# A change to a kernel

A Trainium2 kernel in raw Bass. Each change is traced through the code before it is run; then its result is given, and at the end why.

## The inputs

From the reference program:

~~~python
D_MODEL = 1024
BATCH = 1
SEQ = 256
DEPTH = 2
GRID_W = 64
CTX_LEN = 256
N_MIXERS = 2
EXPAND = 2
E_HY = EXPAND * D_MODEL
FILTER_EMB = 33
FILTER_WIDTH = 64
DECAY_TARGET = 1e-2
FAST_DECAY_PCT = 0.3
SLOW_DECAY_PCT = 1.5
MAX_DECAY = math.log(DECAY_TARGET) / FAST_DECAY_PCT
MIN_DECAY = math.log(DECAY_TARGET) / SLOW_DECAY_PCT
HEAD_DIM = 128
N_HEADS = (EXPAND * D_MODEL) // HEAD_DIM
N_KV = N_HEADS // 4
GROUP = N_HEADS // N_KV
QD = N_HEADS * HEAD_DIM
KVD = N_KV * HEAD_DIM
ROPE_AXIS_DIM = HEAD_DIM // 2
ROPE_THETA = 10000.0
Q_BLOCK = 128
EPS = 1e-6
W_LRU = D_MODEL // 2
LRU_BLOCKS = 8
LRU_C = 8.0
CONV_K = 4
SSM_HEAD_DIM = 64
SSM_D_INNER = D_MODEL
SSM_HEADS = SSM_D_INNER // SSM_HEAD_DIM
SSM_GROUPS = 2
SSM_STATE = 128
SSM_CHUNK = 128
SSM_CONV_CH = SSM_D_INNER + 2 * SSM_GROUPS * SSM_STATE
ATTN_HEAD_DIM = 64
ATTN_Q_HEADS = (D_MODEL // 2) // ATTN_HEAD_DIM
ATTN_KV_HEADS = 2
WINDOW = 128
ATTN_BLOCK = WINDOW
IN_COLS = sum(_SEG)
PEER_HEADS = 8
def setup_inputs(seed=0):
    out = dict(first_inputs(seed))
    for name, value in second_inputs(seed + 1).items():
        if name != "x":
            out[name + "_2"] = value
    return out
def setup_inputs(seed=0):
    import zlib
    import numpy as np
    out = dict(_drawn_inputs(seed))
    spreads = {}
    factors = {'hy_conv_b': 3.066,
     'hy_fb1': 6.618,
     'hy_fb2': 5.535,
     'hy_fb3': 4.985,
     'hy_freq': 4.307,
     'at_q_g': 7.492,
     'at_k_g': 8.0,
     'rg_conv_b_2': 3.534,
     'rg_ba_2': 64.0,
     'rg_bx_2': 47.316,
     'ssm_conv_b_2': 4.157,
     'ssm_d_2': 6.722,
     'ssm_norm_g_2': 5.216,
     'attn_sinks_2': 8.0}
    for name, (base, spread) in spreads.items():
        noise = np.random.default_rng([zlib.crc32(name.encode()), seed]).standard_normal(out[name].shape)
        drawn = base * np.exp(spread * noise) if base else spread * noise
        out[name] = __import__('jax').numpy.asarray(drawn.astype(out[name].dtype))
    for name, factor in factors.items():
        out[name] = (out[name] * factor).astype(out[name].dtype)
    return out
~~~

## The kernel

This version passes the check below. Parts that the changes do not touch are left out, as marked.

~~~python
from contextlib import ExitStack
import numpy as np
import concourse.bass as bass
from concourse import mybir
ALU = mybir.AluOpType
ACT = mybir.ActivationFunctionType
AX_X = mybir.AxisListType.X
F32 = mybir.dt.float32
F32R = mybir.dt.float32r
U32 = mybir.dt.uint32
P = 128
D = 1024
T = 256
T2 = 2 * T
KT = D // P
DEPTH = 2
CHUNK = 2048
UNITS = 4
UNIT = CHUNK // UNITS
RING = 4
E_HY = 2 * D
ADA_EARLY, ADA_LATE = 8, 16
CT = E_HY // P
HEADS, KV_HEADS = 16, 4
LRU_T, XBC_T, Z_T, Q_T = 4, 12, 8, 4
SSM_HEADS, SSM_GROUPS = 16, 2
PEER_HEADS, NKEYS, TOPK = 8, 128, 16
ROWS = 2 * PEER_HEADS
TOP = 16
BLOCKS = NKEYS
EARLY, MID = 32, 8
KEPT = MID + EARLY
MAIN = BLOCKS - KEPT
ALPHA = (2 * DEPTH) ** 0.25
SPLIT_FROM = 11
# ... lines 36 to 42 stand in the diff
LAYER = [("rg_w", 16), ("rg_b", 4), ("ba", 4), ("bx", 4), ("lam", 4), ("ssm_w", 48), ("ssm_b", 12),
         ("dt_bias", 1), ("a_log", 1), ("ssm_d", 8), ("ssm_g", 8), ("ln1_g", 8), ("ln1_b", 8), ("ln2_g", 8),
         ("ln2_b", 8), ("sinks", 8)]
WIDE = [("w_dt", 128), ("keys", 256), ("rg_wax", 1024), ("amask", 2 * T)]
def columns(table):
    at, out = 0, {}
    for name, n in table:
        out[name] = (at, n)
        at += n
    return out, at
class Uses:
    def __init__(self, n):
        self.n, self.base = n, 0
    def at(self, off, i=0, per=0):
        k = self.base + off
        return k % self.n, (k // self.n + i * (per // self.n) if per else k // self.n)
def program(nc, A, out):
    ctx = ExitStack()
    with ctx:
        def sb(name, shape, dt=F32):
            return ctx.enter_context(nc.sbuf_tensor(name, shape, dt))
        def sem(name):
            return ctx.enter_context(nc.semaphore(name))
        def sems(name, n):
            return [sem(f"{name}{i}") for i in range(n)]
# ... lines 68 to 79 left out
        ident, ones, iota = C["ident"], C["ones"], C["iota"]
# ... lines 81 to 95 left out
            def take(self, *shape):
                n = int(np.prod(shape))
                ap = self.mem[:, self.at:self.at + n]
                self.at += n
                assert self.at <= ARENA, self.at
                if len(shape) == 2:
                    ap = ap.rearrange("p (a b) -> p a b", a=shape[0])
                if len(shape) == 3:
                    ap = ap.rearrange("p (a b c) -> p a b c", a=shape[0], b=shape[1])
                if len(shape) == 4:
                    ap = ap.rearrange("p (a b c d) -> p a b c d", a=shape[0], b=shape[1], c=shape[2])
                return ap
        def view(ap, a):
            return ap.rearrange("p (a b) -> p a b", a=a)
        bank = [ctx.enter_context(nc.psum_tensor(f"bank{b}", [P, 512], F32)) for b in range(8)]
        H1_R = view(arena_r("h1_r", 0, 2 * KT * T2)[:, :], 2 * KT)
        H1_HI, H1_LO = H1_R[:, 0:KT, :], H1_R[:, KT:, :]
        c1 = Carve(2 * KT * T2)
        YG_AT = c1.at
        YG = c1.take(CT, T2)
        YG_HI = H1_R
        YG_LO = view(arena_r("yg_r", YG_AT, CT * T2)[:, :], CT)
        hyc_at, hyc_n = columns(HYC)
        hyc_t = c1.take(hyc_n)
        HC = {k: hyc_t[:, a:a + m] for k, (a, m) in hyc_at.items()}
# ... lines 121 to 127 stand in the diff
        PR4_AT = c1.at
        PR4 = c1.take(4, 512)
        CX = c1.take(3, 512)
        U = c1.take(512)
        FOLD = c1.take(2, 2, P)
        ZS1 = c1.take(512)
        YT = c1.take(2, 512)
        HSIN = c1.take(T)
        LATE = c1.take(KT, 256)
        end1 = c1.at
        ADAROW = arena[:, YG_AT:YG_AT + ADA_EARLY * 256].rearrange("p (n c) -> p n c", n=ADA_EARLY)
        HF = Carve(YG_AT + 2 * 3072).take(4, T)
        keep = BLOCKS * T + 2 * UNITS * UNIT
        KEEP1 = arena[:, keep:keep + P]
        SILC = arena[:, keep + P:keep + 3 * P].rearrange("p (k s) -> p k s", s=32)
        LROW = arena[:, keep + 3 * P:keep + 5 * P]
        assert keep + 5 * P <= ARENA - VEC
        adac = KEEP1[:, 0:96].rearrange("p (l n s) -> p l n s", l=2, n=24)
        adag = KEEP1[:, 96:128].rearrange("p (l k s) -> p l k s", l=2, k=8)
        SQ1 = arena[:, 0:KT * T2].rearrange("p (k t) -> p k t", k=KT)
        RS1 = KB
        TM1 = Carve(PR4_AT).take(KT, T2)
        SQT, SQACC = TM1[:, 0:2, :], TM1[:, 2, :]
        assert PR4_AT + KT * T2 <= BLOCKS * T
# ... lines 152 to 172 left out
        OG_LO, OG_HI = view(og_r[:, 0:HEADS * T], HEADS), view(og_r[:, HEADS * T:2 * HEADS * T], HEADS)
# ... lines 174 to 196 left out
        MH_HI = view(arena_r("mh_hi", BLOCKS * T + 2 * UNITS * UNIT, KT * T)[:, :], KT)
        MH_LO = view(arena_r("mh_lo", RG_AT, KT * T)[:, :], KT)
        end3 = c3.at
        MIX_LO = view(arena_r("mix_lo", MIX_AT, 16 * T)[:, :], 16)
        MIX_HI = view(arena_r("mix_hi", PRJ_AT, 16 * T)[:, :], 16)
        YS = SQ
        XN = view(Carve().take(2 * D), 2)
# ... lines 204 to 219 left out
        IDW = arena_r("ident_r", BLOCKS * T + 2 * UNITS * UNIT, 3 * P)
# ... lines 221 to 228 left out
        NEAR = view(wide_t[:, 0:2 * P], 2)
# ... lines 230 to 252 left out
        X = view(res[:, :], KT)
        h = view(res[:, 0:KT * T], KT)
        tmp = view(res[:, KT * T:], KT)
        h_hi = view(res_r[:, KT * T:], KT)
        YQ = tmp
        h_lo2 = view(res_r[:, 0:KT * T], KT)
# ... lines 259 to 275 left out
        ada_rows = sem("ada_rows")
# ... lines 277 to 282 left out
        z_in, hyc_in = sem("z_in"), sem("hyc_in")
# ... lines 284 to 291 left out
        def wide(ap, axis, n):
            shape = list(ap.shape)
            shape.insert(axis, n)
            return ap.unsqueeze(axis).to_broadcast(shape)
# ... lines 296 to 363 left out
        def lo_quarter(v, name, i, j, q, n, buf, last):
            v.wait_ge(split_hi, n + 1)
            v.tensor_tensor(SPLIT[:, buf, 1, :], raw_quarter(name, i, j, q), SPLIT[:, buf, 0, :].bitcast(F32),
                            ALU.subtract).then_inc(split_lo, 1)
            if last:
                v.drain().then_inc(chunk_done[slot_of(name, i, j)[0]], 1)
        def split_activations(v, src, hi, lo):
# ... lines 371 to 374 left out
            for k in range(2):
                v.tensor_tensor(lo[:, k * n:(k + 1) * n, :], src[:, k * n:(k + 1) * n, :],
                                hi[:, k * n:(k + 1) * n, :].bitcast(F32), ALU.subtract)
# ... lines 378 to 385 left out
        def parts_vector(v, src, hi, lo, base):
            for q in range(UNITS):
                v.wait_ge(part_hi, base + q + 1)
                v.tensor_tensor(piece(lo, q), piece(src, q), piece(hi, q).bitcast(F32), ALU.subtract).then_inc(part_lo, 1)
# ... lines 390 to 408 left out
        def ahead(e, n, work, drain, started=False):
# ... lines 410 to 447 left out
        def ada_cols_of(pe, ap, row):
            for n in range(2):
                mm = pe.matmul(ap[:, 2 * n:2 * n + 2], row[:, n * P:(n + 1) * P], C["sel"], start=True, stop=True)
# ... lines 451 to 463 left out
        def ada_bias(v, ap, src, at, n):
            return v.tensor_tensor(ap.rearrange("p (n s) -> p n s", s=2), src.rearrange("p (n s) -> p n s", s=2),
                                   wide(V1["ada_b"][:, at:at + n], 2, 2), ALU.add)
        def ada_scale(v, l, a, b):
            v.scalar_tensor_tensor(adag[:, l, a:b], adac[:, l, 8 + a:8 + b], 1.0,
                                   wide(V1["norm_g"][:, 8 * l + a:8 * l + b], 2, 2), ALU.add, ALU.mult)
# ... lines 470 to 520 left out
        def scaled(v, p):
            q = slice(2 * p, 2 * p + 2)
            v.tensor_tensor(TM1[:, q, :], X[:, q, :], wide(RS1, 1, 2), ALU.mult)
# ... lines 524 to 530 left out
        def rms_lo(v, l, p):
            q = slice(2 * p, 2 * p + 2)
            v.wait_ge(part_hi, rms_parts(l) + p + 1)
            v.tensor_tensor(H1_LO[:, q, :], TM1[:, q, :], H1_HI[:, q, :].bitcast(F32), ALU.subtract).then_inc(part_lo, 1)
# ... lines 535 to 554 left out
        def sums_tensor(pe, half):
            for k in range(4 * half, 4 * half + 4):
                pe.wait_ge(sq_ready, k + 1)
                mm = pe.matmul(bank[3][:, :], ones, SQ1[:, k, :], start=(k == 0), stop=(k == KT - 1))
            if half:
                mm.then_inc(ss_ready, 1)
        def sums1_tensor(pe):
            pe.wait_ge(acc_ready, KT - 2)
            pe.matmul(bank[3][:, :], ones, SQACC, start=True, stop=False)
            pe.wait_ge(sq_ready, 2 * KT)
            pe.matmul(bank[3][:, :], ones, SQT[:, 1, :], start=False, stop=True).then_inc(ss_ready, 1)
# ... lines 566 to 579 left out
        def filter_tensor(pe, q):
# ... lines 581 to 584 left out
            rhs = HC["z"][0:33, :] if q == 0 else HF[0:64, 2, :]
            if q:
                pe.wait_ge(f_sin, q)
            pe.matmul(bank[4][0:64, 0:T], V1["fw"][0:rows, 64 * q:64 * q + 64], rhs,
                      start=True, stop=True).then_inc(f_mm, 1)
        def filter_vector(v, q):
            a, n = HF[0:64, 0, :], HF[0:64, 1, :]
            v.wait_ge(f_mm, q + 1)
            v.tensor_scalar(a, bank[4][0:64, 0:T], V1["fb"][0:64, q:q + 1], V1["freq"][0:64, :], ALU.add, ALU.mult)
            v.drain()
            v.tensor_scalar(n, a, 1.0 / TWO_PI, MAGIC, ALU.mult, ALU.add)
            v.drain()
            v.tensor_scalar(n, n, MAGIC, None, ALU.subtract)
            v.drain()
            v.scalar_tensor_tensor(a, n, -PI_A, a, ALU.mult, ALU.add)
            v.drain()
            v.scalar_tensor_tensor(a, n, -PI_B, a, ALU.mult, ALU.add)
            v.drain()
            v.tensor_scalar(a, a, PI_MAX, -PI_MAX, ALU.min, ALU.max).then_inc(f_arg, 1)
        def filter_scalar(act):
            for q in range(3):
                act.wait_ge(f_arg, q + 1)
                act.activation(HSIN[0:64, :] if q == 2 else HF[0:64, 2, :], HF[0:64, 0, :], ACT.Sin).then_inc(f_sin, 1)
        kf_done = sem("kf_done")
# ... lines 609 to 614 stand in the diff
        t_done = sem("t_done")
        ut_ready = sem("ut_ready")
        udft_done = sem("udft_done")
        uspec_free = sem("uspec_free")
        y_ready = sem("y_ready")
        inv_done = sem("inv_done")
        zs_ready = sem("zs_ready")
        yg_done = sem("yg_done")
        def hyena_tiles(e, head, tail, back, first=None):
            (first or head)(0, 0)
            with e.Fori(0, CT // 2 - 1) as i:
                for j in range(2):
                    tail(i, j)
                    head(i + (j + 1) // 2, (j + 1) % 2)
                    back(i, j)
            i = CT // 2 - 1
            tail(i, 0)
            head(i, 1)
            back(i, 0)
            tail(i, 1)
            back(i, 1)
        def hyena_sync(sp, w_src, dec_src, w4_src):
            with sp.Fori(0, CT // 2) as i:
                for j in range(2):
# ... lines 639 to 648 left out
                    k = (q % 2) * (UNIT // P) + m
                    if parts is not None and k % 2 == 0:
                        pe.wait_ge(part_lo, parts + k // 2 + 1)
                    w = slice(m * P, (m + 1) * P)
                    mm = mm3(pe, bank[t][:, 0:width], SPLIT[:, q, 0, w], SPLIT[:, q, 1, w], H1_HI[:, k, 0:width],
                             H1_LO[:, k, 0:width], k == 0, k == KT - 1)
                mm.then_inc(unit_used, 1)
        def wait_tile(e, name, i, j, t):
            e.wait_ge(unit_used, unit_of(name, i, UNITS * j + 2 * t + 1) + 1 + UNITS)
        def hyena_tensor(pe):
            def head(i, j, parts=None):
                c = 2 * i + j
                pe.wait_ge(kb_ready, c + 2)
                pe.wait_ge(dec_landed[j], 32 * (i + 1))
                pe.wait_ge(late_used, c + 1)
                for tt in range(2):
                    mm = pe.matmul(bank[2][:, tt * 256:(tt + 1) * 256], HSIN[0:64, tt * P:(tt + 1) * P],
                                   DEC[0:64, j, 512:], start=True, stop=True)
                mm.then_inc(kf_done, 1)
                tile_product3(pe, "hy_in", i, 2 * j, 0, T2, parts)
                tile_product3(pe, "hy_in", i, 2 * j, 1, T2)
            def tail(i, j):
                c = 2 * i + j
                pe.wait_ge(hyc_in, 16)
# ... lines 673 to 693 stand in the diff
                tile_product3(pe, "hy_in", i, 2 * j + 1, 0, T2)
                pe.wait_ge(ada_rows, ADA_EARLY + c + 1)
                ada_cols_of(pe, bank[2][:, 256:260], LROW).then_inc(ada_cols, 1)
                pe.wait_ge(u_ready, c + 1)
                pe.wait_ge(yg_done, c + 1)
                for g in range(4):
                    mm = pe.transpose(bank[5][:, g * P:(g + 1) * P], FOLD[:, g // 2, g % 2, :], ident)
                mm.then_inc(t_done, 1)
                tile_product3(pe, "hy_in", i, 2 * j + 1, 1, T2)
                pe.wait_ge(ut_ready, c + 1)
                pe.wait_ge(uspec_free, c + 1)
                for part, (m, b) in enumerate((("fre", 6), ("fim", 7))):
                    for f in range(2):
                        mm = pe.matmul(bank[b][:, f * 256:(f + 1) * 256], HC[m][:, f * P:(f + 1) * P],
                                       UT[:, part * 256:(part + 1) * 256], start=True, stop=True)
                mm.then_inc(udft_done, 1)
            def back(i, j):
                c = 2 * i + j
                pe.wait_ge(y_ready, c + 1)
                for part, m in enumerate(("ire", "iim")):
                    for s in range(2):
                        for f in range(2):
                            mm = pe.matmul(bank[5][:, (2 * part + s) * P:(2 * part + s + 1) * P],
                                           PR4[:, 2 * part, f * 256 + s * P:f * 256 + (s + 1) * P],
                                           HC[m][:, f * P:(f + 1) * P], start=(f == 0), stop=(f == 1))
                mm.then_inc(inv_done, 1)
            hyena_tiles(pe, head, tail, back, first=lambda i, j: head(i, j, rms_parts(0)))
        def hyena_scalar(act):
            act.sem_inc(kspec_ready, 1)
            def hi(i, j, part):
                for q in (2 * part, 2 * part + 1):
                    hi_quarter(act, "hy_in", i, j, q, unit_of("hy_in", i, UNITS * j + q), q)
            hi(0, 0, 1)
            with act.Fori(0, CT // 2) as i:
# ... lines 728 to 734 stand in the diff
                    act.activation(KSPEC[:, 0:3, :], view(bank[3][:, 0:3 * P], 3), ACT.Copy)
                    act.activation(KSPEC[:, 3:5, :], view(bank[4][:, 0:2 * P], 2), ACT.Copy)
                    act.activation(KNORM[:, 0:1], bank[4][:, 2 * P:2 * P + 1], ACT.Copy).then_inc(kspec_ready, 1)
                    hi(i, 2 * j + 1, 1)
                    act.wait_ge(late_done, c + 2)
                    act.activation(LROW, bank[2][:, 0:256], ACT.Copy).then_inc(ada_rows, 1)
                    act.wait_ge(t_done, c + 1)
                    act.activation(UT, bank[5][:, :], ACT.Copy).then_inc(ut_ready, 1)
                    hi(i, 2 * j + 2, 0)
                    wait_tile(act, "hy_in", i, 2 * j + 1, 1)
                    act.wait_ge(yg_done, c + 1)
                    act.activation(ZS1, bank[1][:, :], ACT.Silu).then_inc(bank_free[1], 1)
                    act.drain().then_inc(zs_ready, 1)
                    hi(i, 2 * j + 2, 1)
        def two(ap):
            return ap.rearrange("p (s t) -> p s t", s=2)
        def hyena_vector(v):
            v.sem_inc(uspec_free, 1)
            v.sem_inc(yg_done, 1)
            v.sem_inc(late_used, 1)
            conv_w = V1["conv_w"].rearrange("p (c q k) -> p c q k", c=CT, q=3)
            conv_b = V1["conv_b"].rearrange("p (c q) -> p c q", c=CT)
            def conv(c, q, src):
                o, s = two(CX[:, q, :]), two(src)
                v.tensor_scalar(o, s, conv_w[:, c, q, 1:2], conv_b[:, c, q:q + 1], ALU.mult, ALU.add)
                v.drain()
                v.scalar_tensor_tensor(o[:, :, 1:T], s[:, :, 0:T - 1], conv_w[:, c, q, 0:1], o[:, :, 1:T],
                                       ALU.mult, ALU.add)
                v.drain()
                return v.scalar_tensor_tensor(o[:, :, 0:T - 1], s[:, :, 1:T], conv_w[:, c, q, 2:3], o[:, :, 0:T - 1],
                                              ALU.mult, ALU.add)
            def lo(i, j, part):
                for q in (2 * part, 2 * part + 1):
                    lo_quarter(v, "hy_in", i, j, q, unit_of("hy_in", i, UNITS * j + q), q, q == UNITS - 1)
            lo(0, 0, 1)
            def head(i, j):
                c = 2 * i + j
                v.wait_ge(kf_done, c + 1)
                v.wait_ge(dec_landed[j], 32 * (i + 1))
                v.tensor_tensor(KB, bank[2][:, :], DEC[:, j, 0:512], ALU.mult).then_inc(kb_ready, 1)
# ... lines 775 to 785 stand in the diff
                v.tensor_tensor(U, CX[:, 0, :], CX[:, 1, :], ALU.mult)
                v.drain()
                u = two(U)
                v.tensor_tensor(FOLD[:, 0], u[:, :, 0:P], u[:, :, T - 1:P - 1:-1], ALU.add)
                v.tensor_tensor(FOLD[:, 1], u[:, :, 0:P], u[:, :, T - 1:P - 1:-1], ALU.subtract).then_inc(u_ready, 1)
            def tail(i, j):
                c = 2 * i + j
                lo(i, 2 * j + 1, 1)
                wait_tile(v, "hy_in", i, 2 * j + 1, 0)
                conv(c, 2, bank[0][:, :]).then_inc(bank_free[0], 1)
                lo(i, 2 * j + 2, 0)
                v.wait_ge(ada_cols, ADA_EARLY + c + 1)
                late = KEEP1[:, 4 * ADA_EARLY:96].rearrange("p (c n) -> p c n", c=ADA_LATE)
                bias = V1["ada_b"][:, 2 * ADA_EARLY:48].rearrange("p (c n) -> p c n", c=ADA_LATE)
                v.tensor_tensor(late[:, c, :].rearrange("p (n s) -> p n s", s=2),
                                bank[2][:, 256:260].rearrange("p (n s) -> p n s", s=2), wide(bias[:, c, :], 2, 2),
                                ALU.add).then_inc(late_used, 1)
                v.wait_ge(kspec_ready, c + 2)
                v.reciprocal(KNORM[:, 1:2], KNORM[:, 0:1])
                v.drain()
                v.tensor_scalar(KNORM[:, 2:3], KNORM[:, 1:2], -1.0, None, ALU.mult)
                v.tensor_scalar(YT[:, 0, :], U, col(V1["hy_d"], c), None, ALU.mult)
                lo(i, 2 * j + 2, 1)
                v.wait_ge(udft_done, c + 1)
# ... lines 810 to 820 stand in the diff
            def back(i, j):
                c = 2 * i + j
                v.wait_ge(inv_done, c + 1)
                halves = bank[5][:, :].rearrange("p (a s t) -> p a s t", a=2, s=2)
                y = two(YT[:, 1, :])
                y0 = two(YT[:, 0, :])
                lo_half, hi_half = slice(0, P), slice(T - 1, P - 1, -1)
                v.scalar_tensor_tensor(y[:, :, lo_half], halves[:, 1], KNORM[:, 1:2], y0[:, :, lo_half], ALU.mult, ALU.add)
                v.scalar_tensor_tensor(y[:, :, hi_half], halves[:, 1], KNORM[:, 2:3], y0[:, :, hi_half], ALU.mult, ALU.add)
                v.drain()
                v.scalar_tensor_tensor(y[:, :, lo_half], halves[:, 0], KNORM[:, 1:2], y[:, :, lo_half], ALU.mult, ALU.add)
                v.scalar_tensor_tensor(y[:, :, hi_half], halves[:, 0], KNORM[:, 1:2], y[:, :, hi_half], ALU.mult, ALU.add)
                v.drain()
                v.tensor_tensor(YT[:, 1, :], YT[:, 1, :], CX[:, 2, :], ALU.mult)
                v.drain()
                v.wait_ge(zs_ready, c + 1)
                v.tensor_tensor(YG[:, c, :], YT[:, 1, :], ZS1, ALU.mult).then_inc(yg_done, 1)
            hyena_tiles(v, head, tail, back)
            v.drain()
            ada_scale(v, 1, 0, KT)
            v.drain()
        def add_gated(v, name, l, seqs):
            def add(i, j):
                n = i * RING + j
                b, _ = bank_of(name, i, j)
# ... lines 846 to 895 left out
        def prep_tensor(pe):
            for g in range(KV_HEADS):
                pe.wait_ge(head_sq, g + 1)
                pe.matmul(bank[2 + g][:, :], ones, PRB[:, g, :], start=True, stop=True).then_inc(head_ss, 1)
# ... lines 900 to 917 left out
        def prep_vector(v):
# ... lines 919 to 932 left out
            for g in range(KV_HEADS):
                v.drain()
                v.wait_ge(head_turned, g + 1)
                v.tensor_tensor(RT1[:, 0:T], KR[:, g, 0:T], RO["cos"], ALU.mult)
                v.tensor_tensor(RT2[:, 0:T], bank[2 + g][:, 0:T], RO["sin"], ALU.mult)
# ... lines 938 to 949 left out
        def heads_tensor(pe):
            pe.wait_ge(q_in, 1)
            def squares(n):
                pe.wait_ge(head_sq, KV_HEADS + n + 1)
                pe.matmul(bank[0][:, :], ones, SQA, start=True, stop=True).then_inc(head_ss, 1)
# ... lines 955 to 1021 left out
        def heads_vector(v):
# ... lines 1023 to 1025 left out
            def normed(n):
# ... lines 1027 to 1031 left out
                v.tensor_tensor(two(RT1), two(QN), wide(RO["cos"], 1, 2), ALU.mult)
            def rotated(n):
                v.wait_ge(head_turned, KV_HEADS + n + 1)
                v.tensor_tensor(two(RT2), two(bank[0][:, :]), wide(RO["sin"], 1, 2), ALU.mult)
# ... lines 1036 to 1041 left out
            def pair(g, pp, more):
                n = 2 * g + pp
                for q in range(4):
                    v.wait_ge(s_done, 4 * n + q + 1)
                    v.reduce_max(STAT[:, 0, q:q + 1], bank[4 + q][:, :], AX_X)
# ... lines 1047 to 1178 left out
        def norm1_vector(v, l):
# ... lines 1180 to 1188 left out
            for k2 in range(4):
                v.wait_ge(part_hi, (5 + 2 * l) * UNITS + k2 + 1)
                v.tensor_tensor(two_tiles(h_lo2, k2), two_tiles(HX, k2), two_tiles(h_hi, k2).bitcast(F32),
                                ALU.subtract).then_inc(part_lo, 1)
# ... lines 1193 to 1262 left out
        def rows_vector(v, l):
            for k2 in range(4):
                v.wait_ge(mh_hi, 4 * l + k2 + 1)
                v.tensor_tensor(two_tiles(MH_LO, k2), two_tiles(h, k2), two_tiles(MH_HI, k2).bitcast(F32),
                                ALU.subtract).then_inc(mh_lo, 1)
# ... lines 1268 to 1382 left out
        def front_tensor(pe, l, tile):
# ... lines 1384 to 1392 left out
            pe.matmul(bank[5][:, :], ones[0:16, :], ADP[0:16, tile, :], start=True, stop=True).then_inc(bcast_done, 1)
# ... lines 1394 to 1413 left out
        def squares_tensor(pe, l, g):
# ... lines 1415 to 1417 left out
            for t in range(4):
                mm = pe.matmul(bank[6][:, 256:512], ones, YQ[:, 4 * g + t, :], start=(t == 0), stop=(t == 3))
# ... lines 1420 to 1430 left out
        def out_tensor(pe, l, j):
            name = f"out{l}"
            pe.wait_ge(part_lo, (4 + 2 * l) * UNITS + j // 2 + 1)
            for q in range(UNITS):
                k, half = OUT_K[2 * j + q // 2], q % 2
                pe.wait_ge(split_lo, unit_of(name, 0, UNITS * j + q) + 1)
                for tt in range(2):
                    s = slice(tt * P, (tt + 1) * P)
                    mm = mm3(pe, mix_acc(tt, half)[:, :], MIX_HI[:, k, s], MIX_LO[:, k, s], SPLIT[:, q, 0, :],
                             SPLIT[:, q, 1, :], False, True, skip_group_check=True)
# ... lines 1441 to 1521 left out
        def values_scalar(act, l):
            act.wait_ge(vtk_mm, l + 1)
            act.activation(VTK, view(bank[2][:, 0:2 * P], 2), ACT.Copy).then_inc(vtk_ready, 1)
# ... lines 1525 to 1634 left out
        def softplus_rows(v, l):
# ... lines 1636 to 1646 left out
            for c in range(2):
                s = slice(c * P, (c + 1) * P)
                v.tensor_tensor_scan(cum[:, s], ones[0:16, :], da[:, s], 0.0, ALU.mult, ALU.add)
            v.drain().then_inc(dec_in, 1)
            v.tensor_tensor(AD[0:16], wide(cum, 1, SSM_HEADS), wide(ident[0:16, 0:16], 2, T), ALU.mult)
# ... lines 1652 to 1677 left out
        def columns_vector(v, l):
            v.wait_ge(colt_done, l + 1)
            v.tensor_copy(COLS, view(bank[3][:, 0:80], 5))
            v.drain().then_inc(cols_ready, 1)
        def maxima_vector(v, l, m0):
            sinks = LV[l]["sinks"].rearrange("p (m h) -> p m h", h=2)
            sm, st = SM[m0 % 2], ST[m0 % 2]
            for hh in range(2):
# ... lines 1686 to 1689 left out
                v.reduce_max(st[:, 0, c], view(sm[:, hh, :], 2), AX_X)
# ... lines 1691 to 1694 left out
        def normed_vector(v, l, m0):
            m, sm, st = 4 * l + m0, SM[m0 % 2], ST[m0 % 2]
            for hh in range(2):
# ... lines 1698 to 1703 left out
                v.tensor_tensor(view(sm[:, hh, :], 2), view(sm[:, hh, :], 2), wide(st[:, 4, c], 2, T),
# ... lines 1705 to 1718 left out
        def cb_vector(v, l, g):
            v.drain()
            v.wait_ge(cb_done, 2 * l + g + 1)
            v.tensor_tensor(CBM, view(bank[2][:, 0:2 * P], 2), wide(C["causal"], 1, 2), ALU.mult)
            v.tensor_copy(BT, bank[2][:, 2 * P:3 * P]).then_inc(cb_ready, 1)
        cols4 = COLS.rearrange("p a (n h) -> p a n h", h=2)
        def decayed_vector(v, l, tile):
# ... lines 1726 to 1728 left out
            v.tensor_tensor(seg, seg, wide(CBM, 1, 2), ALU.mult)
            v.tensor_tensor(EX1[:, par], EX1[:, par], wide(PRJ[:, C0 + tile // 4, P:2 * P], 1, 2),
                            ALU.mult).then_inc(m_ready, 1)
        def inputs_vector(v, l, tile):
            m, par = 8 * l + tile, tile % 2
            v.wait_ge(xt_done, m + 1)
            v.tensor_tensor(XDT[:, :, par, :].rearrange("p c (h d) -> p c h d", h=2),
                            bank[4][:, 0:2 * P].rearrange("p (c h d) -> p c h d", c=2, h=2),
                            wide(cols4[:, 0:2, tile, :], 3, 64), ALU.mult)
# ... lines 1738 to 1740 left out
            v.tensor_tensor(view(XDS, 2), view(XDT[:, 0, par, :], 2), wide(cols4[:, 4, tile, :], 2, 64),
                            ALU.mult).then_inc(xdt_ready, 1)
            v.wait_ge(bcast_done, m + 1)
            for hh in range(2):
                for c in range(2):
                    v.tensor_scalar(SEG[:, par, 2 * hh + c, :], bank[5][:, (2 * hh + c) * P:(2 * hh + c + 1) * P],
                                    cols4[:, 2 + c, tile, hh:hh + 1], 0.0, ALU.subtract, ALU.min)
# ... lines 1748 to 1764 left out
        def mix_vector(v, l, n):
            q = OUT_K[4 * n] // 4
            v.wait_ge(part_hi, (4 + 2 * l) * UNITS + n + 1)
            v.tensor_tensor(piece(MIX_LO, q), piece(MIX, q), piece(MIX_HI, q).bitcast(F32), ALU.subtract).then_inc(part_lo, 1)
        def mixer_vector(v, l):
# ... lines 1770 to 1828 left out
            v.tensor_tensor(MIX[:, 0:4, :], view(RG[:, 4, :], 4), PRJ[:, GATE0:GATE0 + 4, :], ALU.mult)
# ... lines 1830 to 1861 left out
        def peer_units(e, name, unit, begin=None, middle=None):
            def step(i, j, more):
# ... lines 1864 to 1866 left out
                if middle:
                    middle(i, j)
# ... lines 1869 to 1882 left out
        def peer_tensor(pe, l):
# ... lines 1884 to 1935 left out
            for tt in range(2):
                for k in range(KT):
                    turn = IDW[:, P:3 * P] if k % 2 == 0 else IDW[:, 0:2 * P]
                    acc = peer_acc(tt, k // 4)[:, (k % 4) // 2 * T:((k % 4) // 2 + 1) * T]
                    pe.matmul(acc, h_hi[:, k, tt * P:(tt + 1) * P], turn, start=(k % 4 == 0), stop=False)
                    pe.matmul(acc, h_lo2[:, k, tt * P:(tt + 1) * P], turn, start=False, stop=(k % 4 == 3))
            def rows_product(half, buf, par):
                v_hi, v_lo = SPLIT[:, buf, 0, :], SPLIT[:, buf, 1, :]
                for tt in range(2):
                    s = slice(tt * P, (tt + 1) * P)
                    mm = mm3(pe, peer_acc(tt, half)[:, :], GPR[:, par, 0, s], GPR[:, par, 1, s], v_hi, v_lo,
                             False, True, skip_group_check=True)
# ... lines 1948 to 1972 left out
        def peer_scalar(act, l):
# ... lines 1974 to 1980 left out
            for f in range(8):
                act.wait_ge(sc_done, 8 * l + f + 1)
                act.activation(SC[:, 4 * f:4 * f + 4, :], view(bank[2 + f % 4][:, :], 4), ACT.Copy).then_inc(sc_in, 1)
# ... lines 1984 to 1998 left out
            for tt in range(2):
                act.wait_ge(ijt_done, 2 * l + tt + 1)
                a = act.activation(PAIR[:, :, tt * P:(tt + 1) * P], view(bank[2 + tt][:, 0:3 * P], 3), ACT.Copy)
            a.then_inc(pair_ready, 1)
            act.drain()
            def hots_scalar(n):
                act.wait_ge(g_done, GROUPS * l + n + 1)
                t = 4 * (n % 2) + 1
                act.activation(NEAR[:, n % 2, :], iota, ACT.Abs, scale=-1.0, bias=pair[:, 2, n // 2, t, :])
                act.drain()
                act.activation(OHB[:, t, :], NEAR[:, n % 2, :], ACT.Relu, scale=-1.0, bias=ones[:, 0:1]).then_inc(hot_c, 1)
# ... lines 2010 to 2015 left out
            for n in range(GROUPS):
# ... lines 2017 to 2019 left out
                act.activation(G4[:, n, :, 0:MAIN + MID], view(bank[4 + n % 4][:, :], 4)[:, :, 0:MAIN + MID],
# ... lines 2021 to 2024 left out
            if l + 1 < DEPTH:
                act.drain()
                act.dma_start(wide_t[:], A["wide"][l + 1]).then_inc(wide_in, 16)
# ... lines 2028 to 2032 left out
            peer_units(act, name, lambda *a: hi_quarter(act, name, *a),
                       begin=lambda: act.wait_ge(unit_used, unit_of(name, 0, 2) + UNITS), middle=gelu)
# ... lines 2035 to 2060 left out
        def peer_vector(v, l):
# ... lines 2062 to 2075 left out
            with v.Fori(0, NR // TOP) as i:
                for a in range(TOP):
                    v.tensor_tensor(view(WK[:, a, 0, :], TOPK), wide(tv4[:, i, a, 0, :], 2, TOPK),
                                    wide(tv4[:, i, a, 1, :], 1, TOPK), ALU.add)
# ... lines 2080 to 2084 left out
            g0 = view(IJG[:, 0, :], NR)
            v.tensor_tensor(g0, BV, wide(BV[:, :, 0], 2, TOPK), ALU.subtract).then_inc(gate_in, 1)
# ... lines 2087 to 2094 left out
            for m in range(2):
                v.drain()
                v.tensor_tensor(eq, wide(PAF[:, m, :], 2, TOPK), wide(iota[:, 0:TOPK], 1, NR * TOPK), ALU.is_equal)
                v.drain()
                v.tensor_tensor(EQ2.rearrange("p n (k a) -> p n k a", a=TOPK), EQ.rearrange("p n (k a) -> p n k a", a=TOPK),
                                wide(tif[:, :, m, :], 2, TOPK), ALU.mult)
                v.drain()
                v.reduce_sum(IJG[:, 1 + m, :], eq2, AX_X)
            v.wait_ge(gate_exp, l + 1)
            v.reduce_sum(MXS[:, 0, :], g0, AX_X)
# ... lines 2105 to 2107 left out
            v.scalar_tensor_tensor(g0, g0, 1.0 / ALPHA, wide(MXS[:, 1, :], 2, TOPK), ALU.mult, ALU.mult)
# ... lines 2109 to 2114 left out
            def gated(b, x):
                v.wait_ge(g_in, GROUPS * l + x + 5)
                v.tensor_tensor(G4[:, x, :, MAIN + MID:], view(bank[4 + b][:, :], 4)[:, :, MAIN + MID:], G4[:, x, :, MAIN + MID:], ALU.mult)
# ... lines 2118 to 2139 left out
            def gate(i, j):
# ... lines 2141 to 2148 left out
                v.tensor_tensor(g_lo, GA, g_hi.bitcast(F32), ALU.subtract).then_inc(gp_ready, 1)
            peer_units(v, name, lambda i, j, q, n, buf: lo_quarter(v, name, i, j, q, n, buf, q == 3), middle=gate)
            name = f"post{l}"
            def kept(i, j, par, mid):
# ... lines 2153 to 2159 left out
                v.tensor_tensor(g_lo, g, g_hi.bitcast(F32), ALU.subtract).then_inc(gp_ready, 1)
# ... lines 2161 to 2172 left out
        def _(sp):
            sp.dma_start(vec_t, A["vec"]).then_inc(vec_in, 16)
            sp.dma_start(HC["z"], A["hyc"][:, hyc_n - T:hyc_n]).then_inc(z_in, 16)
# ... lines 2176 to 2185 left out
            sp.dma_start(wide_t[:], A["wide"][0]).then_inc(wide_in, 16)
# ... lines 2187 to 2204 left out
        def _(pool):
            pool.wait_ge(ada_rows, ADA_EARLY)
            pool.dma_start(hyc_t[:, 0:hyc_n - T], A["hyc"][:, 0:hyc_n - T]).then_inc(hyc_in, 16)
# ... lines 2208 to 2216 left out
        def _(act):
# ... lines 2218 to 2222 left out
            act.wait_ge(yg_done, CT + 1)
# ... lines 2224 to 2320 left out
            pe.sem_inc(rg_act, 4)
            pe.sem_inc(g_done, 2)
            pe.sem_inc(g_in, 4)
            for l in range(DEPTH):
                mixer_tensor(pe, l)
                tokens_tensor(pe, 2 * l + 1, f"out{l}")
                peer_tensor(pe, l)
                norm2_tensor(pe, l)
def tiles(w, order, kt):
    k, n = w.shape
    t = w.reshape(kt, P, n // P, P).transpose(2, 1, 0, 3)[list(order)].reshape(len(order), P, kt * P)
    per = CHUNK // (kt * P)
    return np.ascontiguousarray(t.reshape(-1, per, P, kt * P).transpose(0, 2, 1, 3).reshape(-1, P, CHUNK))
def cols(v):
    return np.asarray(v).reshape(-1, P).T
def rows_to(a, rows=P):
    a = np.asarray(a)
    return np.concatenate([a, np.zeros((rows - a.shape[0],) + a.shape[1:], a.dtype)], 0) if a.shape[0] < rows else a
def constants():
    f = np.float32
    s = np.arange(P)
    q, k = np.arange(P)[:, None], np.arange(T)[None, :]
    block0 = (k <= q)
    block1 = np.where(k < P, k > q, k - P <= q)
    amask = np.where(np.stack([block0, block1], 1), 0.0, -1e30).astype(f)
# ... lines 2346 to 2359 stand in the diff
    iim[0] /= 2
    split = lambda m: m.reshape(2, P, -1).transpose(1, 0, 2).reshape(P, -1)
    lin = np.linspace(0.0, 1.0, T, dtype=f)[:, None]
# ... lines 2363 to 2376 stand in the diff
    rot = np.zeros((P, P))
    for base in (0, 64):
        for c in range(32):
            rot[base + c + 32, base + c] = -1
            rot[base + c, base + c + 32] = 1
    rope = np.concatenate([np.cos(angle.astype(f)).T, np.sin(angle.astype(f)).T, rot], 1).astype(f)
    return const, amask.reshape(P, -1), hyc, np.ascontiguousarray(d.astype(f)), rope
def layout(a):
    f = np.float32
    one = lambda v: rows_to(np.asarray(v).reshape(-1, 1))
    const, amask, hyc, decay, rope = constants()
    x = np.concatenate([a["x"][0].T.reshape(KT, P, T), a["ctx"][0].T.reshape(KT, P, T)], 2).transpose(1, 0, 2)
    inner = CT
    conv_w = a["hy_conv_w"][0].reshape(3, 3, CT, P)[:, [1, 2, 0]]
    conv_b = a["hy_conv_b"][0].reshape(3, CT, P)[[1, 2, 0]]
    vec = np.concatenate([
        np.stack([cols(a["c"][0]), cols(a["c_ctx"])], 2).reshape(P, 16),
        np.concatenate([cols(a["norm_g"][l]) for l in range(2)], 1),
        np.concatenate([cols(a["ada_b"][l]) for l in range(2)], 1),
        conv_w.transpose(3, 2, 1, 0).reshape(P, 144), conv_b.transpose(2, 1, 0).reshape(P, 48),
        cols(a["hy_d"][0]), one(a["at_q_g"][0]), one(a["at_k_g"][0]),
        one(a["hy_fb1"][0]), one(a["hy_fb2"][0]), one(a["hy_fb3"][0]), one(a["hy_freq"][0]),
        cols(a["emb_ln_g_2"]), cols(a["emb_ln_b_2"]),
        rows_to(a["hy_fw1"][0]), rows_to(a["hy_fw2"][0]), rows_to(a["hy_fw3"][0])], 1)
    lay, wide = [], []
    for l in range(DEPTH):
        wax = np.zeros((2, LRU_T, P, P), f)
# ... lines 2404 to 2407 left out
        keys = np.zeros((P, 256), f)
        keys[0:64, 0:P] = a["peer_keys_2"][l, 0].T
        keys[64:P, P:] = a["peer_keys_2"][l, 1].T
        lay.append(np.concatenate([
            a["rg_conv_w_2"][l].reshape(4, LRU_T, P).transpose(2, 1, 0).reshape(P, 16), cols(a["rg_conv_b_2"][l]),
            cols(a["rg_ba_2"][l]), cols(a["rg_bx_2"][l]), cols(a["rg_lambda_2"][l]),
            a["ssm_conv_w_2"][l].reshape(4, XBC_T, P).transpose(2, 1, 0).reshape(P, 48), cols(a["ssm_conv_b_2"][l]),
# ... lines 2415 to 2417 left out
        wide.append(np.concatenate([
            a["w_in_2"][l][:, 3584:3600].reshape(KT, P, 16).transpose(1, 0, 2).reshape(P, 128), keys,
            wax.transpose(2, 0, 1, 3).reshape(P, 1024), amask], 1))
    hy = [t for c in range(CT) for t in (CT + c, 2 * CT + c, c, 3 * CT + c)]
    w4 = a["hy_fw4"][0].reshape(64, 2, CT, P).transpose(2, 0, 1, 3).reshape(CT, 64, 256)
    at = a["at_w_in"][0]
    arrays = {
        "const": const, "vec": vec, "lay": np.stack(lay), "wide": np.stack(wide), "hyc": hyc, "decay": decay, "rope": rope, "w4": w4, "xin": x,
        "w_ada": a["ada_w"].reshape(2, KT, P, 12, 256).transpose(0, 3, 2, 1, 4).reshape(24, P, CHUNK),
# ... lines 2427 to 2431 left out
    for l in range(DEPTH):
        w = a["w_in_2"][l]
        heads = [hd for m in range(4) for hd in (m, m + 4)]
        wq = w[:, 3600:4112].reshape(D, 8, 64)[:, heads].reshape(D, 512)
        wcat = np.concatenate([w[:, 0:512], w[:, 2048:3584], wq, w[:, 4112:4368], w[:, 512:2048]], 1)
# ... lines 2437 to 2439 left out
        wo = np.concatenate([wo[0:512], wo[1536:].reshape(8, 64, D)[heads].reshape(512, D), wo[512:1536]], 0)
        arrays[f"w_out{l}"] = wo.reshape(16, P, D)[OUT_K].reshape(8, 2, P, D).transpose(0, 2, 1, 3).reshape(8, P, CHUNK)
        arrays[f"w_wq{l}"] = tiles(a["peer_wq_2"][l], range(8), KT)
        u = a["peer_u_2"][l].reshape(P, BLOCKS, KT, P).transpose(1, 3, 2, 0).reshape(BLOCKS, P, D)
        v = a["peer_v_2"][l].reshape(P, BLOCKS, D).transpose(1, 0, 2)
        arrays[f"w_peer{l}"] = np.concatenate([u, v], 2)
    return {k: np.ascontiguousarray(v) for k, v in arrays.items()}
def kernel(**inputs):
# ... lines 2448 to 2455 left out
    return r.results[0]["out_h"].transpose(2, 1, 0).reshape(1, T, D)
~~~

## The check

Each version is built for the chip and then run in the instruction-level simulator with its race detector on. The run must end, and the outputs must be finite and agree with the reference within bounds. A version can fail by a data race, a semaphore race, a deadlock, NaN or inf, wrong values, a read of memory that it has not written, or a refusal by the build. The simulator fills memory that was never written with NaN and refuses most reads of bytes that still belong to an earlier tile. The race detector takes semaphore waits and drains, with what follows from them, as order. Queue order serves between TensorE's matmuls and transposes, except in the row-tile case below; on another engine it does not order a compute instruction's write after an earlier compute instruction's read, whatever the distance. It also counts as data races, when nothing orders them, two engines on one PSUM bank and 32-partition quadrant, reads included; two matmuls from different row tiles of one tiling mode into one bank and quadrant; and two Pool instructions in which different Q7 cores both read or both write the same 16 partitions, the cores being counted from each operand's start partition. A wait on an engine's compute instruction covers its earlier compute instructions. Most reads of SBUF or PSUM bytes last written under another tensor's name are refused, padding included.

## Change 1, to the kernel above

~~~diff
--- before.py
+++ after.py
@@ -36,7 +36,7 @@
 OUT_K = [*range(4, 12), *range(0, 4), *range(12, 16)]
 LOG1P_TERMS = [1.0 / n for n in (15, 13, 11, 9, 7, 5, 3)]
 CONST = [("ident", P), ("ones", P), ("iota", P), ("causal", P), ("eps6", 1), ("eps5", 1), ("epsh", 1), ("sel", 2)]
-HYC = [("re", 2 * T), ("sn", 2 * T), ("rex", 2 * P), ("fre", T), ("fim", T), ("ire", T), ("iim", T), ("z", T)]
+HYC = [("ce", P), ("rex", P), ("co", P), ("se", P), ("so", P), ("row", P), ("m", 2), ("fre", T), ("fim", T), ("ire", T), ("iim", T), ("z", T)]
 ROPE = [("cos", T), ("sin", T), ("rot", P)]
 VEC1 = [("c", 16), ("norm_g", 16), ("ada_b", 48), ("conv_w", 144), ("conv_b", 48), ("hy_d", 16), ("q_g", 1),
         ("k_g", 1), ("fb", 3), ("freq", 1), ("emb_g", 8), ("emb_b", 8), ("fw", 192)]
@@ -121,7 +121,9 @@
         DEC = c1.take(2, 768)
         KB = c1.take(512)
         KSD = c1.take(2, 256)
+        KF = c1.take(4, P)
         KABS = c1.take(512)
+        KSUM = c1.take(P)
         UT = c1.take(512)
         KSPEC = c1.take(5, P)
         KNORM = c1.take(3)
@@ -609,6 +611,7 @@
         kb_ready = sem("kb_ready")
         ksd_ready = sem("ksd_ready")
         kabs_ready = sem("kabs_ready")
+        kabs_in = sem("kabs_in")
         kdft_done = sem("kdft_done")
         kspec_ready = sem("kspec_ready")
         u_ready = sem("u_ready")
@@ -673,21 +676,14 @@
                 pe.wait_ge(ksd_ready, c + 1)
                 pe.wait_ge(kabs_ready, c + 1)
                 pe.wait_ge(kspec_ready, c + 1)
-                for f in range(2):
-                    for tt in range(2):
-                        pe.matmul(bank[3][:, f * P:(f + 1) * P], HC["re"][:, tt * T + f * P:tt * T + (f + 1) * P],
-                                  KSD[:, 0, tt * P:(tt + 1) * P], start=(tt == 0), stop=(tt == 1))
-                for tt in range(2):
-                    pe.matmul(bank[3][:, 2 * P:3 * P], HC["rex"][:, tt * P:(tt + 1) * P],
-                              KSD[:, 0, tt * P:(tt + 1) * P], start=(tt == 0), stop=(tt == 1))
-                for f in range(2):
-                    for tt in range(2):
-                        pe.matmul(bank[4][:, f * P:(f + 1) * P], HC["sn"][:, tt * T + f * P:tt * T + (f + 1) * P],
-                                  KSD[:, 1, tt * P:(tt + 1) * P], start=(tt == 0), stop=(tt == 1))
-                for g in range(4):
-                    mm = pe.matmul(bank[4][:, 2 * P:2 * P + 1], KABS[:, g * P:(g + 1) * P], ones[:, 0:1],
-                                   start=(g == 0), stop=(g == 3))
-                mm.then_inc(kdft_done, 1)
+                middle = wide(KSD[0:1, 0, P:2 * P], 1, 2)
+                pe.matmul(view(bank[3][:, 0:2 * P], 2), HC["row"][0:1, :], middle, start=True, stop=False, skip_group_check=True)
+                pe.matmul(bank[3][:, 0:P], HC["ce"], KF[:, 0, :], start=False, stop=True, skip_group_check=True)
+                pe.matmul(bank[3][:, P:2 * P], HC["rex"], KF[:, 0, :], start=False, stop=True, skip_group_check=True)
+                pe.matmul(bank[3][:, 2 * P:3 * P], HC["co"], KF[:, 1, :], start=True, stop=True)
+                pe.matmul(bank[4][:, 0:P], HC["se"], KF[:, 2, :], start=True, stop=True)
+                pe.matmul(bank[4][:, P:2 * P], HC["so"], KF[:, 3, :], start=True, stop=True)
+                pe.matmul(bank[4][:, 2 * P:2 * P + 1], KSUM, ones[:, 0:1], start=True, stop=True).then_inc(kdft_done, 1)
                 pe.wait_ge(kb_ready, c + 3)
                 pe.wait_ge(late_landed, 16 * (c + 1))
                 ada_rows_of(pe, bank[2], lambda k: LATE[:, k, :]).then_inc(late_done, 1)
@@ -728,7 +724,7 @@
                 for j in range(2):
                     c = 2 * i + j
                     act.wait_ge(kb_ready, c + 3)
-                    act.activation(KABS, KB, ACT.Abs).then_inc(kabs_ready, 1)
+                    act.activation(KABS, KB, ACT.Abs).then_inc(kabs_in, 1)
                     hi(i, 2 * j + 1, 0)
                     act.wait_ge(kdft_done, c + 1)
                     act.wait_ge(uspec_free, c + 1)
@@ -775,11 +771,18 @@
                 v.drain()
                 kb = KB.rearrange("p (a f c) -> p a f c", a=2, f=2)
                 v.tensor_tensor(view(KSD[:, 0, :], 2), kb[:, :, 0, :], kb[:, :, 1, :], ALU.add)
-                v.tensor_tensor(view(KSD[:, 1, :], 2), kb[:, :, 0, :], kb[:, :, 1, :],
-                                ALU.subtract).then_inc(ksd_ready, 1)
+                v.tensor_tensor(view(KSD[:, 1, :], 2), kb[:, :, 0, :], kb[:, :, 1, :], ALU.subtract)
+                v.drain()
+                s0, s1, d0, d1 = KSD[:, 0, 0:P], KSD[:, 0, P:], KSD[:, 1, 0:P], KSD[:, 1, P:]
+                v.tensor_tensor(KF[:, 0, :], s0, s1, ALU.add)
+                v.scalar_tensor_tensor(KF[:, 1, :], s1, HC["m"][:, 1:2], s0, ALU.mult, ALU.add)
+                v.tensor_tensor(KF[:, 2, :], d0, d1, ALU.subtract)
+                v.scalar_tensor_tensor(KF[:, 3, :], d0, HC["m"][:, 0:1], d1, ALU.mult, ALU.add).then_inc(ksd_ready, 1)
                 wait_tile(v, "hy_in", i, 2 * j, 0)
                 conv(c, 0, bank[0][:, :]).then_inc(bank_free[0], 1)
                 lo(i, 2 * j + 1, 0)
+                v.wait_ge(kabs_in, c + 1)
+                v.reduce_sum(KSUM, KABS.rearrange("p (g c) -> p c g", g=4), AX_X).then_inc(kabs_ready, 1)
                 wait_tile(v, "hy_in", i, 2 * j, 1)
                 conv(c, 1, bank[1][:, :]).then_inc(bank_free[1], 1)
                 v.drain()
@@ -810,11 +813,11 @@
                 ur = bank[6][:, :].rearrange("p (f s c) -> p f s c", f=2, s=2)
                 ui = bank[7][:, :].rearrange("p (f s c) -> p f s c", f=2, s=2)
                 pr = [PR4[:, n, :].rearrange("p (f s c) -> p f s c", f=2, s=2) for n in range(4)]
-                v.tensor_tensor(pr[0], ur, wide(KSPEC[:, 0:2, :], 2, 2), ALU.mult)
+                v.tensor_tensor(pr[0], ur, wide(KSPEC[:, 0:3:2, :], 2, 2), ALU.mult)
                 v.tensor_tensor(pr[1], ui, wide(KSPEC[:, 3:5, :], 2, 2), ALU.mult)
                 v.tensor_tensor(pr[2], ur, wide(KSPEC[:, 3:5, :], 2, 2), ALU.mult)
-                v.tensor_tensor(pr[3][:, 0], ui[:, 0], wide(KSPEC[:, 2, :], 1, 2), ALU.mult)
-                v.tensor_tensor(pr[3][:, 1], ui[:, 1], wide(KSPEC[:, 1, :], 1, 2), ALU.mult).then_inc(uspec_free, 1)
+                v.tensor_tensor(pr[3][:, 0], ui[:, 0], wide(KSPEC[:, 1, :], 1, 2), ALU.mult)
+                v.tensor_tensor(pr[3][:, 1], ui[:, 1], wide(KSPEC[:, 2, :], 1, 2), ALU.mult).then_inc(uspec_free, 1)
                 v.drain()
                 v.tensor_tensor(PR4[:, 0, :], PR4[:, 0, :], PR4[:, 1, :], ALU.subtract)
                 v.tensor_tensor(PR4[:, 2, :], PR4[:, 2, :], PR4[:, 3, :], ALU.add).then_inc(y_ready, 1)
@@ -2346,14 +2349,21 @@
     const = np.concatenate([np.eye(P), np.ones((P, P)), np.tile(s, (P, 1)), (s[:, None] <= s[None, :]),
                             np.full((P, 1), 1e-6), np.full((P, 1), 1e-5), np.full((P, 1), 1e-5 / ALPHA ** 2),
                             (s[:, None] % 32 == np.arange(2)[None, :])], 1).astype(f)
-    t, fr = np.arange(T)[:, None], np.arange(T)[None, :]
+    turn = np.concatenate([np.arange(P), [P], np.arange(T - 1, P, -1)])
+    order = np.concatenate([np.arange(0, T, 2), np.arange(1, T, 2)])
+    t, fr = np.arange(P)[:, None], order[None, :]
     ang = 2 * np.pi * ((t * fr) % T2) / T2
-    alt = (-1.0) ** np.arange(T)
+    alt = (-1.0) ** np.arange(P)
     re, sn = np.cos(ang), -np.sin(ang)
+    ce, co, se, so = re[:, 0:P], re[:, P:], sn[:, 0:P], sn[:, P:].copy()
+    so[0] = -alt
+    row = np.zeros((P, P))
+    row[0] = alt - 1
+    ones = (np.arange(P)[:, None] > 0) * np.array([[1.0, -1.0]])
     at = 2 * np.pi * ((2 * np.arange(P)[:, None] + 1 - T) * fr % (2 * T2)) / (2 * T2)
     fre, fim = np.cos(at), -np.sin(at)
     fim[:, 0] = -np.sin(np.pi * (np.arange(P) - (T - 1) / 2))
-    rex = re[:, 0:P].copy()
+    rex = ce.copy()
     rex[:, 0] = alt
     ire, iim = fre.T * (2.0 / T2), fim.T * (2.0 / T2)
     ire[0] /= 2
@@ -2363,14 +2373,14 @@
     wv = (f(2 * np.pi) * np.arange(T, dtype=f)[:, None] / f(T)).astype(f)
     bands = np.linspace(1e-4, 15, 16, dtype=f)[None, :]
     arg = (bands * wv).astype(f)
-    z = np.concatenate([lin, np.cos(arg), -np.sin(arg)], 1).astype(f).T
-    hyc = np.concatenate([split(re), split(sn), split(rex), fre, fim, split(ire), split(iim), rows_to(z)], 1).astype(f)
+    z = np.concatenate([lin, np.cos(arg), -np.sin(arg)], 1).astype(f).T[:, turn]
+    hyc = np.concatenate([ce, rex, co, se, so, row, ones, fre, fim, split(ire), split(iim), rows_to(z)], 1).astype(f)
     lo, hi = np.log(1e-2) / 1.5, np.log(1e-2) / 0.3
     deltas = np.abs(np.linspace(lo, hi, E_HY, dtype=f))
     dec = np.exp(-lin * deltas[None, :]).astype(f)
     back = dec.copy()
     back[0] = 0
-    d = np.stack([dec, back], 1).reshape(2, P, 2, CT, P).transpose(3, 1, 0, 2, 4).reshape(CT, P, 512)
+    d = np.stack([dec[turn], back[turn]], 1).reshape(2, P, 2, CT, P).transpose(3, 1, 0, 2, 4).reshape(CT, P, 512)
     inv = (1.0 / (10000.0 ** (np.arange(0, 64, 2, dtype=f) / f(64)))).astype(f)
     row, col = (np.arange(T) // 64).astype(f), (np.arange(T) % 64).astype(f)
     angle = np.concatenate([row[:, None] * inv, row[:, None] * inv, col[:, None] * inv, col[:, None] * inv], 1)
~~~

### Trace

1. The diff, in order.
- `HYC`: `re`, `sn`, `rex` (1280 columns) become `ce`, `rex`, `co`, `se`, `so`, `row` (768) plus `m` (2).
- Carve: `KF` (4 x 128) and `KSUM` (128) are added.
- `kabs_in` is a new semaphore.
- PE `tail`: 14 matmuls into banks 3 and 4 become 7. One has K=1 from `row` and a broadcast `middle`.
- Scalar: the `KABS` write now increments `kabs_in`.
- Vector `head`: four folds into `KF`, two of them reading `HC["m"]`. A reduce of `KABS` into `KSUM` increments `kabs_ready`.
- Vector `tail`: `KSPEC` indices change.
- Host: `turn` and `order`, the new tables, permuted `z` and decay.

2. Time order. `turn` is 0..127, then 128, then 255..129, which is 128+1+127 = 256 entries. Half 1 row 0 holds time 128, and row p holds 256-p. `z` columns and the decay rows take the same `turn`, so `HSIN` and `DEC` agree. `back[0] = 0` comes before the permutation. The absolute sum does not depend on order.

3. Cosine folding: do rows 0 come out right? For p>0, cos at 256-p is (-1)^f cos at p, so even f takes s0+s1 (`KF` 0) and odd f takes s0-s1 (`KF` 1, `m` column 1 = -1). At p=0, time 128 gives (-1)^k for f=2k. `ce[0]` is 1, and `row[0] = alt - 1` times `middle = KSD[0:1, 0, P:2P]` adds the difference. For odd f it is 0, and `m[0,1]` is 0. Nyquist: `rex[:,0] = alt`, time 128 gives +1, and `row[0][0]` is 0. This holds.

4. Sine folding. Even f: the value at 256-p is opposite, giving d0-d1; both p=0 terms vanish. Odd f: equal, giving d0+d1. At p=0, `KF` 3 is d1, and `so[0] = -alt` equals -sin(pi f/2). Correct.

5. Spectrum placement. Bank 3 holds ce, rex, co, so `KSPEC` 0, 1, 2. `KSPEC[:, 0:3:2, :]` picks even and odd; `pr[3]` takes 1 (rex) for the even half and 2 (co) for the odd half. `fre`, `fim`, `ire` and `iim` all derive from the reordered `fr`, and index 0 is still frequency 0. The local `row` is reassigned only after `hyc` is built. The values agree.

6. PSUM accumulation. The K=1 matmul has `start=True` over columns 0..255 of bank 3, and the next two have `start=False` on 0..127 and 128..255, so they add to set bits. The `co` matmul then starts at 256..383. By the Trainium skill's PSUM page that clears bits and not data, and the earlier groups have finished. The K=1 tile starts at row 0 and the others use the whole array; they are not two row tiles of one mode. The operands are fp32 in SBUF with fp32 output.

7. Space. `hyc_n` goes from 2560 to 2050; with 640 added the net is +130 columns. From 16384: hyc 18434, DEC 19970, KB 20482, KSD 20994, KF 21506, KABS 22018, KSUM 22146, UT 22658, KSPEC 23298, KNORM 23301 = `PR4_AT`. 23301 + 4096 = 27397, at most 32768. `LATE` ends at 31749, below `keep`. `TM1` still ends exactly with `U`. The host concat order matches the table: 6 x 128, 2, 4 x 256, 256 = 2050.

8. Does the new `kabs_in` wait block? For c=0, the scalar engine waits `kb_ready` 3, which vector `head` supplies before its folds, writes `KABS`, and only then runs `hi(i, 2j+1, 0)`. Vector does `lo(i, 2j+1, 0)` before `kabs_in` >= 1, and that `lo` already needs the later `hi`. The same order holds at c=7 and c=15. No cycle appears.

9. Reuse of `KABS`, `KSUM`, `KF`. The scalar write of `KABS` for c+1 waits for `kb_ready` c+4, incremented by vector after the reduce for c. Vector rewrites `KF` and `KSUM` in `head` c+1 after `tail` c waited `kspec_ready` c+2, which follows `kdft_done`. The `v.drain()` after `KSD` orders the folds' reads. `KB` is read by the scalar engine before `kabs_in`, which vector passes before rewriting it. PE reads `KF` after `ksd_ready` and `KSUM` after `kabs_ready`. All closed.

10. Who writes `HC["m"]`, and what orders vector's read after it? The columns lie at 768..769 of `hyc_t`. The writer is `pool.dma_start(hyc_t[:, 0:hyc_n - T], A["hyc"][:, 0:hyc_n - T]).then_inc(hyc_in, 16)`, covering columns 0..1793, issued after `ada_rows` reaches 8. The printed waiter is `pe.wait_ge(hyc_in, 16)`, inside PE `tail`.

11. Vector's first `head(0, 0)` waits `kf_done` >= 1 and `dec_landed[0]` >= 32, writes `KB`, drains, makes `KSD`, drains, then reads `HC["m"][:, 1:2]` and `HC["m"][:, 0:1]`. Does `kf_done` carry the load? PE `head(0, 0)` increments it after `kb_ready`, `dec_landed` and `late_used`, with no `hyc_in` wait; PE reaches that wait only in `tail(0, 0)`, after `head`. `tail` then also needs `ksd_ready` >= 1, which these folds produce, so nothing from `tail` can precede the read. `dec_landed` counts the decay and w4 loads, other DMAs.

12. Could an earlier wait on `ada_rows` serve? It orders the issue of the DMA at most. The Trainium skill's DMA page says data has landed only once the full semaphore increment has arrived, and that issue order on other DMAs gives nothing. The `z` columns have a separate `z_in` and do not cover `m`. The body of the vector block before `hyena_vector` is left out; the printed vector code before this change read no `hyc` table, so a wait there had no use, and the diff adds none. The read and the DMA write are therefore unordered on the printed lines.

13. What shows first? The load is about 0.9 MB, issued once the early ada rows are done, while norm work still precedes `head`. It may well have landed in simulated time, so the values would be right, while the race detector has no edge. If it were late, unwritten bytes would be read instead, a less likely sight of the same fault.

14. Weighing: the algebra, space, PSUM and the `kabs_in` chain hold. The fault is the vector read of `HC["m"]` without `hyc_in`, missing on every schedule. The forecast is a data race between the `hyc` DMA and the `KF` folds at c=0, with a read of unwritten memory as the second possibility.

Verdict before the run: it fails with a data race (chance of passing: 12 in 100).

### Result

The version failed with a data race.

~~~text
RaceCondition: Single-core race (core 0)
READ(arena_51) without proper synchronization with prior op WRITE(arena_51) that updates hyc_in to 16, but this READ only waited on hyc_in >= 0. The prior op is SDMA packets on SWDGE queue 0 (qPoolDynamic) engines 0,1,2,3,4,5,6,7,8,9,10,11,12,13,14,15 (#0 on engine 0).
Prior Instruction I-821 :  PL DMACopy wait:S[ada_rows]>=8 out=[dt.float32@arena_51_set+16384:[[40192, 128], [1, 1794]]] in=[dt.float32@in_hyc_set:[[2050, 128], [1, 1794]]] queue=qPoolDynamic mode=Copy oob_is_err=True cce_op=AluOpType.bypass single_packet=False ant_dge_precooked=False  update:S[hyc_in]+=16
Current Instruction I-4768 : DVE TensorScalarPtr out=[dt.float32@arena_51_set+21122:[[40192, 128], [1, 128]]] in=[dt.float32@arena_51_set+20610:[[40192, 128], [1, 128]], dt.float32@arena_51_set+17153:[[40192, 128], [1, 1]], dt.float32@arena_51_set+20482:[[40192, 128], [1, 128]]] op0=AluOpType.mult reverse0=False op1=AluOpType.add reverse1=False apply_transpose=False is_tensor_scalar_addr=False is_scalar_tensor_tensor=True is_tensor_tensor_scan=False negate_second_output=False 
~~~

## Trying a fix

Steps 10 to 12 found it. The READ at `arena_51` column 17153 is `HC["m"][:, 1:2]`, in the fold that writes `KF[:, 1, :]` at 21122. The unordered WRITE is the Pool DMA of 1794 columns from 16384, which signals `hyc_in`. Vector needs its own wait before both `m` reads.

~~~diff
--- before.py
+++ after.py
@@ -774,4 +774,5 @@
                 v.tensor_tensor(view(KSD[:, 1, :], 2), kb[:, :, 0, :], kb[:, :, 1, :], ALU.subtract)
                 v.drain()
+                v.wait_ge(hyc_in, 16)
                 s0, s1, d0, d1 = KSD[:, 0, 0:P], KSD[:, 0, P:], KSD[:, 1, 0:P], KSD[:, 1, P:]
                 v.tensor_tensor(KF[:, 0, :], s0, s1, ALU.add)
~~~

Every read of `HC["m"]` now follows the full count of 16, so the load is ordered before both scalar operands. The count is never consumed on the printed lines, so repeating the wait in each `head` is harmless. The load needs only `ada_rows` at 8, likely reached before `hyena_vector`, so no cycle is expected. What remains is a second fault hidden by this one, in `KSUM`, the K=1 accumulation or the values; the trace found none. Chance of passing: 88 in 100.

The patched version passed the check.

The pass confirms that the missing order was the wait on `hyc_in`; the patched version was not run on a chip. The patch cures the fault and keeps all of the change. At c=0 the folds can no longer run ahead of the load; in later rounds the wait is already met, so one wait before the loop would order the same reads. That was not run, and that it cannot block rests on the left-out start of the blocks.

## Why change 1 failed

The deciding rule is in the Trainium skill's DMA page: data has landed only when the full increment has arrived. In the earlier kernel, the printed lines use the tables of this load only in PE matmuls, behind the wait in PE `tail`. A chip would be exposed too: a late load gives stale mask values and wrong spectra. Whether it would be late there is not run.

The trace in hindsight. The forecast was right. Steps 10 to 12 decided it, and they hold. Step 12 rested partly on the left-out start of the vector block; the message's "hyc_in >= 0" settles that no wait on that semaphore stood there. Step 13's guess that the load may already have landed stays open. The patched version differs from the failing one by one wait, so its pass supports the folding, space, PSUM and `kabs_in` steps in the simulator.

To carry over. When a change makes another engine read a column of a table loaded by DMA, check that this engine itself, or a semaphore chain into it before the read, waits for the load's full count. A wait in a later stage of another engine does not cover it.
